# Two-layer trunk: feed-forward, mLSTM, latent attention, Fourier mixing and per-layer embeddings

A Trainium2 kernel in Tile, and a series of changes to it. Each change is traced through the code, then its result is given.

The kernel keeps the residual `h` in SBUF for two layers and runs `ffn`, `mix`, `ffn` and `ple` on it in each. Most weights arrive by DMA through `stream`, which splits each chunk into a high and a low part (`whi`, `wlo`), and `mm3` adds three matmuls per product. PSUM is eight banks, four under tag "ps" and four under tag "pm", and ScalarE and VectorE copy results out to SBUF tiles whose tags in `mix` mostly have the slot counts of `SLOTS`. In `mix` the TensorE order is fixed by `tc.manual_schedule`, and the generator `filler` inserts projection matmuls between the mLSTM steps. All semaphores are generated from tile reads and writes, and a tile's slot is reused once its last reader is done.

## The inputs

The reference program's inputs, by name, type and shape:

~~~text
x: float32 [1, 512, 1024]
p: float32 [2, 1, 512, 256]
positions: int32 [1, 512]
ffn1_norm: float32 [2, 1024]
ffn1_w_gate: float32 [2, 1024, 2816]
ffn1_w_up: float32 [2, 1024, 2816]
ffn1_w_down: float32 [2, 2816, 1024]
mix_norm: float32 [2, 1024]
w_in: float32 [2, 1024, 1744]
mla_q_norm: float32 [2, 384]
mla_w_uq: float32 [2, 384, 768]
mla_kv_norm: float32 [2, 256]
mla_w_ukv: float32 [2, 256, 1024]
mlstm_conv_w: float32 [2, 5, 256]
mlstm_conv_b: float32 [2, 256]
mlstm_w_q: float32 [2, 4, 64, 64]
mlstm_w_k: float32 [2, 4, 64, 64]
mlstm_i_bias: float32 [2, 2, 4]
mlstm_f_bias: float32 [2, 2, 4]
mlstm_head_norm: float32 [2, 256]
mlstm_skip: float32 [2, 256]
fnet_w: float32 [2, 4, 64, 64]
fnet_b: float32 [2, 256]
w_out: float32 [2, 1024, 1024]
ffn2_norm: float32 [2, 1024]
ffn2_w_gate: float32 [2, 1024, 2816]
ffn2_w_up: float32 [2, 1024, 2816]
ffn2_w_down: float32 [2, 2816, 1024]
ple_gate_norm: float32 [2, 1024]
ple_w_gate: float32 [2, 1024, 1024]
ple_w_proj: float32 [2, 256, 1024]
ple_post_norm: float32 [2, 1024]
final_norm: float32 [1024]
~~~

## The kernel

This version passes the check below.

~~~python
import math
from contextlib import ExitStack
import numpy as np
import concourse.bass as bass
import concourse.tile as tile
from concourse import mybir
from concourse._compat import with_exitstack
F32 = mybir.dt.float32
F32R = mybir.dt.float32r
I32 = mybir.dt.int32
AF = mybir.ActivationFunctionType
ALU = mybir.AluOpType
AX = mybir.AxisListType
P = 128
L = 2
D = 1024
T = 512
NT = T // P
NK = D // P
DFF = 2816
NF = DFF // P
QL = 384
KVL = 256
NH = 4
PLE = 256
EPS = 1e-6
HALF = T // 2
FILL = (1, 1, 1, 1, 1, 1, 1, 1)
FILS = (0, 0, 0, 0)
NB = HALF + 2
CHUNK = 8 * P
MLA_SCALE = (128 + 64) ** -0.5
_G = {}
_off = 0
for _n, _w in (("ffn1", 8), ("mix", 8), ("ffn2", 8), ("pleg", 8), ("post", 8), ("qn", 3), ("kvn", 2),
               ("cw", 10), ("cb", 2), ("hn", 2), ("skip", 2), ("fb", 2), ("ifb", 16)):
    _G[_n] = (_off, _w)
    _off += _w
GW = _off
NG = L * GW + 8
C_ID = 0
C_ID2 = C_ID + P
C_DFT = C_ID2 + 64
C_INV = C_DFT + 2 * P
C_SGN = C_INV + 1
C_N = C_SGN + 1
TWO_PI = 2.0 * math.pi
_c1 = math.floor(TWO_PI * 2 ** 9) / 2 ** 9
_c2 = math.floor((TWO_PI - _c1) * 2 ** 21) / 2 ** 21
_c3 = TWO_PI - _c1 - _c2
CH = {}
_n = 0
def _chunks(name, count):
    global _n
    CH[name] = _n
    _n += count
_chunks("f1gu", 2 * NF)
_chunks("f1d", NF)
_chunks("inN", 3)
_chunks("inT", 10)
_chunks("inF", 2)
_chunks("small", 1)
_chunks("ukvv", 1)
_chunks("uqr", 1)
_chunks("ukq", NH)
_chunks("out", 8)
_chunks("f2gu", 2 * NF)
_chunks("f2d", NF)
_chunks("proj", 2)
_chunks("gate", 8)
NCH = _n
@with_exitstack
def trunk(ctx: ExitStack, tc, xT, pT, pos, W, gains, cst, dftc, out):
    nc = tc.nc
    pools = lambda name, bufs, **kw: ctx.enter_context(tc.tile_pool(name=name, bufs=bufs, **kw))
    cp = pools("cp", 1)
    hp = pools("hp", 1)
    xp = pools("xp", 1)
    wp = pools("wp", 3)
    sp = pools("sp", 2)
    ps = pools("ps", 4, space=bass.MemoryType.PSUM)
    def bank(tag="ps"):
        return ps.tile([P, T], F32, tag=tag, name=tag)
    mm = nc.tensor.matmul
    V, S, G = nc.vector, nc.scalar, nc.gpsimd
    gv = cp.tile([P, NG], F32, name="gv")
    nc.scalar.dma_start(gv, gains)
    cs = cp.tile([P, C_N], F32, name="cs")
    ident = cs[:, C_ID:C_ID + P]
    ones = cp.tile([P, 1], F32, name="ones")
    V.memset(ones, 1.0)
    identr = cp.tile([P, P], F32R, name="identr")
    ident2 = cp.tile([P, 64], F32R, name="ident2")
    mask = cp.tile([P, 2 * P], F32R, name="mask")
    def late_constants():
        S.copy(identr, ident)
        S.copy(ident2, cs[:, C_ID2:C_ID2 + 64])
        m = sp.tile([P, T], F32, tag="sq", name="m", bufs=1)[:, 0:2 * P]
        V.memset(m, 0.0)
        for d in range(2):
            b = m[:, d * P:(d + 1) * P]
            sgn = 1 if d == 0 else -1
            G.affine_select(b, b, pattern=[[sgn, P]], compare_op=ALU.is_ge, fill=-1e30, base=0, channel_multiplier=-sgn)
        S.copy(mask, m)
    def gcol(l, name, i=0):
        o, _ = _G[name]
        c = l * GW + o + i
        return gv[:, c:c + 1]
    def lo_of(lo, x, hi):
        V.tensor_tensor(lo, x, hi.bitcast(F32), op=ALU.subtract)
    def split(hi, lo, x):
        S.copy(hi, x)
        lo_of(lo, x, hi)
    ahead = {}
    def stream(l, c, width=CHUNK):
        if (l, c) in ahead:
            return ahead.pop((l, c))
        raw = wp.tile([P, width], F32, tag="wraw", name="wraw", bufs=3)
        nc.sync.dma_start(raw, W[l, c, :, 0:width])
        hi = wp.tile([P, width], F32R, tag="whi", name="whi")
        lo = wp.tile([P, width], F32R, tag="wlo", name="wlo")
        split(hi, lo, raw)
        return hi, lo
    def mm3(o, wh, wl, xh, xl, first, last):
        mm(o, wh, xh, start=first, stop=False)
        mm(o, wh, xl, start=False, stop=False)
        mm(o, wl, xh, start=False, stop=last)
    def rsqrt(y, v, n):
        s = sp.tile([P, n], I32, tag="rs_i", name="rs_i")
        V.tensor_single_scalar(s, v.bitcast(I32), 1, op=ALU.arith_shift_right)
        g = sp.tile([P, n], I32, tag="rs_g", name="rs_g")
        V.tensor_scalar(g, s, -1.0, 1597463007.0, op0=ALU.mult, op1=ALU.add)
        g = g.bitcast(F32)
        for i in range(3):
            a = sp.tile([P, n], F32, tag="rs_a", name="rs_a")
            V.scalar_tensor_tensor(a, g, -0.5, g, op0=ALU.mult, op1=ALU.mult)
            V.tensor_tensor(a, a, v, op=ALU.mult)
            t = y if i == 2 else sp.tile([P, n], F32, tag="rs_y", name="rs_y")
            V.scalar_tensor_tensor(t, a, 1.5, g, op0=ALU.add, op1=ALU.mult)
            g = t
    class Norm:
        def __init__(self, n):
            self.n, self.acc = n, None
        def add(self, x):
            if self.acc is None:
                self.acc = sp.tile([P, T], F32, tag="sqacc", name="sqacc")
                S.activation(self.acc, x, AF.Square)
            else:
                sq = sp.tile([P, T], F32, tag="sq", name="sq", bufs=1)
                S.activation(sq, x, AF.Square)
                V.tensor_tensor(self.acc, self.acc, sq, op=ALU.add)
        def tok(self):
            pt = bank("pm")
            for c in range(NT):
                mm(pt[:, c:c + 1], self.acc[:, c * P:(c + 1) * P], ones, start=True, stop=True)
            var = sp.tile([P, NT], F32, tag="var", name="var")
            V.tensor_scalar(var, pt[:, 0:NT], 1.0 / self.n, EPS, op0=ALU.mult, op1=ALU.add)
            r = sp.tile([P, NT], F32, tag="rtok", name="rtok", bufs=4)
            rsqrt(r, var, NT)
            return r
        def bc(self, r, scale=1.0):
            pb = bank("pm")
            for c in range(NT):
                mm(pb[:, c * P:(c + 1) * P], r[:, c:c + 1].to_broadcast([P, P]), ident, start=True, stop=True)
            rb = sp.tile([P, T], F32, tag="rbc", name="rbc", bufs=3)
            S.activation(rb, pb, AF.Copy, scale=scale)
            return rb
    cosT = cp.tile([P, T], F32, name="cosT")
    sinT = cp.tile([P, T], F32, name="sinT")
    def rope_tables():
        def tile(tag, dt=F32, bufs=None):
            return sp.tile([P, T], dt, tag=tag, name="rope", bufs=bufs)
        pi = tile("sq", I32, 1)
        nc.scalar.dma_start(pi, pos)
        r = tile("rbc", bufs=3)
        V.tensor_copy(r, pi)
        V.tensor_scalar(r, r, cs[:, C_INV:C_INV + 1], None, op0=ALU.mult)
        k = tile("rbc", bufs=3)
        V.tensor_scalar(k, r, 1.0 / TWO_PI, None, op0=ALU.mult)
        big = 1.5 * 2.0 ** 23
        V.tensor_scalar(k, k, big, None, op0=ALU.add)
        V.tensor_scalar(k, k, -big, None, op0=ALU.add)
        k1 = tile("sqacc")
        big1 = 1.5 * 2.0 ** 34
        V.tensor_scalar(k1, k, big1, None, op0=ALU.add)
        V.tensor_scalar(k1, k1, -big1, None, op0=ALU.add)
        k0 = tile("sqacc")
        V.tensor_tensor(k0, k, k1, op=ALU.subtract)
        for m, cc in ((k1, _c1), (k0, _c1), (k1, _c2), (k0, _c2), (k, _c3)):
            V.scalar_tensor_tensor(r, m, -cc, r, op0=ALU.mult, op1=ALU.add)
        V.tensor_scalar(r, r, math.pi, -math.pi, op0=ALU.min, op1=ALU.max)
        sn = tile("sq", bufs=1)
        S.activation(sn, r, AF.Sin)
        S.activation(r, r, AF.Sin, scale=0.5)
        V.tensor_scalar(sinT, sn, cs[:, C_SGN:C_SGN + 1], None, op0=ALU.mult)
        V.tensor_tensor(r, r, r, op=ALU.mult)
        V.tensor_scalar(cosT, r, -2.0, 1.0, op0=ALU.mult, op1=ALU.add)
    h = hp.tile([P, NK, T], F32, name="h")
    class Stage:
        def __init__(self, g):
            self.g, self.norm = g, Norm(D)
            self.hi, self.lo = [None] * NK, [None] * NK
        def chunk(self, m, norm=True):
            xh = xp.tile([P, T], F32R, tag="xh", name="xh", bufs=NK)
            S.activation(xh, h[:, m], AF.Copy, scale=self.g(m))
            xl = xp.tile([P, T], F32R, tag="xl", name="xl", bufs=NK)
            V.scalar_tensor_tensor(xl, h[:, m], self.g(m), xh.bitcast(F32), op0=ALU.mult, op1=ALU.subtract)
            self.hi[m], self.lo[m] = xh, xl
            if norm:
                self.norm.add(h[:, m])
        def tok(self):
            self.rt = self.norm.tok()
        def bc(self):
            self.rb = self.norm.bc(self.rt)
    def blocks(o, hi, lo, st, base=0):
        for k in range(NK):
            b = slice((base + k) * P, (base + k + 1) * P)
            mm3(o, hi[:, b], lo[:, b], st.hi[k], st.lo[k], k == 0, k == NK - 1)
    def ffn(l, cgu, cd, st, nxt, first=False):
        with tc.tile_pool(name="ap", bufs=2) as ap:
            acts, todo = [], []
            ready = 2 if first else 0
            def gated(pg, pu):
                t = ap.tile([P, T], F32, tag="t", name="t")
                V.tensor_tensor(t, pg, st.rb, op=ALU.mult)
                S.activation(t, t, AF.Silu)
                a = ap.tile([P, T], F32, tag="a", name="a")
                V.tensor_tensor(a, pu, t, op=ALU.mult)
                ah = ap.tile([P, T], F32R, tag="ah", name="ah", bufs=NF)
                al = ap.tile([P, T], F32R, tag="al", name="al", bufs=NF)
                split(ah, al, a)
                acts.append((ah, al))
            for f in range(NF):
                ps2 = []
                for i in range(2):
                    wh, wl = stream(l, cgu + 2 * f + i)
                    ps2.append(bank("pm" if i else "ps"))
                    blocks(ps2[i], wh, wl, st)
                    if 2 * f + i == ready:
                        st.tok()
                    if 2 * f + i == ready + 1:
                        st.bc()
                todo.append(ps2)
                if 2 * f + 1 > ready:
                    for x in todo:
                        gated(*x)
                    todo = []
                if first and f == 3:
                    late_constants()
                    rope_tables()
            cur, at = None, -1
            for m in range(NK):
                py = bank("pm" if m % 2 else "ps")
                for f in range(NF):
                    b = m * NF + f
                    if b // 8 != at:
                        at = b // 8
                        cur = stream(l, cd + at)
                    c = slice((b % 8) * P, (b % 8 + 1) * P)
                    mm3(py, cur[0][:, c], cur[1][:, c], acts[f][0], acts[f][1], f == 0, f == NF - 1)
                y = ap.tile([P, T], F32, tag="t", name="t")
                V.tensor_tensor(y, py, st.rb, op=ALU.mult)
                V.scalar_tensor_tensor(h[:, m], y, 0.5, h[:, m], op0=ALU.mult, op1=ALU.add)
                nxt.chunk(m)
    def mix(l, st, nxt):
        with tc.tile_pool(name="mp", bufs=1) as mp, tc.manual_schedule(engines={mybir.EngineType.PE}):
            SLOTS = {"t2": 5, "tm": 3, "w1": 6, "sx": 4, "cx": 4, "m": 6, "hs": 2, "lat": 10}
            def t2(name, tag="t2", dt=F32):
                return mp.tile([P, T], dt, tag=tag, name=name, bufs=SLOTS[tag])
            def pair(name, tag):
                return t2(name + "h", tag, F32R), t2(name + "l", tag, F32R)
            def xpair():
                return (xp.tile([P, T], F32R, tag="xh", name="xh", bufs=NK),
                        xp.tile([P, T], F32R, tag="xl", name="xl", bufs=NK))
            def inT(i, tag="ps"):
                wh, wl = stream(l, CH["inT"] + i)
                pt = bank(tag)
                blocks(pt, wh, wl, st)
                return pt
            ys = [None] * NK
            def tokens(first, n, width, after=()):
                per = -(-NK // n)
                pns = [bank() for _ in range(NT)]
                for k in range(NK):
                    if k % per == 0:
                        wh, wl = stream(l, first + k // per, width * min(per, NK - k))
                    b = slice((k % per) * width, (k % per + 1) * width)
                    for c in range(NT):
                        ts = slice(c * P, (c + 1) * P)
                        xh, xl, pn = st.hi[k][:, ts], st.lo[k][:, ts], pns[c][:, 0:width]
                        mm(pn, xh, wh[:, b], start=k == 0, stop=False)
                        mm(pn, xh, wl[:, b], start=False, stop=False)
                        mm(pn, xl, wh[:, b], start=False, stop=k == NK - 1)
                    if k in after:
                        after[k]()
                return pns
            va = mp.tile([P, NT, NH, 65], F32, name="va")
            V.memset(va[:, :, :, 64:65], 1.0)
            g16 = mp.tile([P, NT, 16], F32, name="g16")
            o = l * GW + _G["ifb"][0]
            pns = tokens(CH["inN"], 3, 272, {3: st.tok, 6: st.bc})
            pmx = [inT(j, "pm") for j in range(2)]
            for c in range(NT):
                V.scalar_tensor_tensor(g16[:, c], pns[c][:, 256:272], st.rt[:, c:c + 1], gv[:, o:o + 16],
                                       op0=ALU.mult, op1=ALU.add)
                S.activation(va[:, c, :, 0:64], pns[c][:, 0:256].rearrange("p (h d) -> p h d", d=64), AF.Copy,
                             scale=st.rt[:, c:c + 1])
            plat = [inT(4), inT(5)]
            f8 = g16[:, :, 8:16]
            na = mp.tile([P, NT, 8], F32, name="na")
            V.scalar_tensor_tensor(na, f8, -1.0, f8, op0=ALU.mult, op1=ALU.min)
            S.activation(na, na, AF.Exp)
            S.activation(na, na, AF.Ln, bias=1.0)
            gp = mp.tile([P, NT, 2, 2, 32], F32, name="gp")
            V.memset(gp, 0.0)
            V.tensor_copy(gp[:, :, 0, :, 0:4], g16[:, :, 0:8].rearrange("p c (d h) -> p c d h", d=2))
            for d in range(2):
                V.scalar_tensor_tensor(gp[:, :, 1, d, 0:4], f8[:, :, 4 * d:4 * d + 4], 0.0, na[:, :, 4 * d:4 * d + 4],
                                       op0=ALU.min, op1=ALU.subtract)
            def row(name):
                return t2(name, "w1")[0:64]
            zrow = row("zrow")[:, 0:P]
            V.memset(zrow, 0.0)
            pq = bank("pm")
            for c in range(NT):
                nc.tensor.transpose(pq[:, c * P:(c + 1) * P], gp[:, c].rearrange("p q d h -> p (q d h)"), ident)
            iT, lfT = row("iT"), row("lfT")
            S.copy(iT, pq[0:64])
            S.copy(lfT, pq[64:128])
            mT, bT = row("mT"), row("bT")
            for d in range(2):
                q = slice(32 * d, 32 * d + 32)
                v = slice(None) if d == 0 else slice(None, None, -1)
                V.tensor_tensor_scan(mT[q, v], lfT[q, v], iT[q, v], 0.0, op0=ALU.add, op1=ALU.max)
                for c in range(NT):
                    bc, lc = bT[q, c * P:(c + 1) * P], lfT[q, c * P:(c + 1) * P]
                    V.tensor_tensor_scan(bc[:, v], zrow[q], lc[:, v], 0.0, op0=ALU.add, op1=ALU.add)
            mprev = mp.tile([64, NT], F32, name="mprev")
            V.memset(mprev, 0.0)
            m3 = mT.rearrange("p (c t) -> p c t", t=P)
            b3 = bT.rearrange("p (c t) -> p c t", t=P)
            V.tensor_copy(mprev[0:32, 1:NT], m3[0:32, 0:NT - 1, P - 1])
            V.tensor_copy(mprev[32:64, 0:NT - 1], m3[32:64, 1:NT, 0])
            blm = mp.tile([64, NT], F32, name="blm")
            V.tensor_tensor(blm[0:32], b3[0:32, :, P - 1], m3[0:32, :, P - 1], op=ALU.subtract)
            V.tensor_tensor(blm[32:64], b3[32:64, :, 0], m3[32:64, :, 0], op=ALU.subtract)
            dec = mp.tile([64, NT], F32, name="dec")
            V.tensor_tensor(dec, blm, mprev, op=ALU.add)
            S.activation(dec, dec, AF.Exp)
            qhl = mp.tile([P, T], F32R, name="qhl")
            rhl = mp.tile([P, T], F32R, name="rhl")
            qa, qb = t2("qa"), t2("qb")
            V.tensor_tensor(iT, iT, bT, op=ALU.subtract)
            V.tensor_tensor(bT, bT, mT, op=ALU.subtract)
            for z, d in ((iT, qhl), (bT, rhl)):
                S.copy(d[0:64], z)
                lo_of(d[64:128], z, d[0:64])
            V.tensor_scalar(qb[0:64], mT, -1.0, None, op0=ALU.mult)
            for q, z, w in ((qa, iT, blm), (qb[64:128], bT, mprev)):
                V.tensor_tensor(q[0:64].rearrange("p (c t) -> p c t", t=P), z.rearrange("p (c t) -> p c t", t=P),
                                w.unsqueeze(2).to_broadcast([64, NT, P]), op=ALU.add)
            cols = []
            for n, z in ((1, qa), (2, qb)):
                pq = bank("pm")
                w = 64 * n
                for c in range(NT):
                    nc.tensor.transpose(pq[:, c * w:(c + 1) * w], z[0:w, c * P:(c + 1) * P], ident[0:w, 0:w])
                src = pq[:, 0:NT * w].rearrange("p (c a d h) -> p c a d h", a=n, d=2, h=32)[:, :, :, :, 0:4]
                for a in range(n):
                    dst = mp.tile([P, NT, 2, 4], F32, name="col%d%d" % (n, a))
                    S.activation(dst, src[:, :, a], AF.Exp)
                    cols.append(dst)
            wsN, emN, wstN = cols
            pd = bank("pm")
            for j in range(4):
                for e in range(2):
                    r = 32 * (j // 2) + 2 * (j % 2) + e
                    mm(pd[64 * e:64 * e + 64, 4 * j:4 * j + 4], ident[0:64, r:r + 1].to_broadcast([64, 64]), dec,
                       start=True, stop=True)
            decN = mp.tile([P, 4, NT], F32, name="decN")
            V.tensor_copy(decN, pd[:, 0:16].rearrange("p (j c) -> p j c", c=NT))
            plat += [inT(6), inT(7)]
            xc, xcs, sg = [], [], []
            for j in range(2):
                mx = t2("mx")
                V.tensor_tensor(mx, pmx[j], st.rb, op=ALU.mult)
                acc = t2("cacc")
                V.tensor_scalar(acc, mx, gcol(l, "cw", 2 * 2 + j), None, op0=ALU.mult)
                for i in (0, 1, 3, 4):
                    a, b = max(0, 2 - i), T - max(0, i - 2)
                    V.scalar_tensor_tensor(acc[:, a:b], mx[:, a + i - 2:b + i - 2], gcol(l, "cw", 2 * i + j), acc[:, a:b],
                                           op0=ALU.mult, op1=ALU.add)
                x1 = t2("xc", "sx")
                S.activation(x1, acc, AF.Silu, bias=gcol(l, "cb", j))
                hl = pair("xc", "cx")
                split(hl[0], hl[1], x1)
                V.tensor_scalar(x1, x1, gcol(l, "skip", j), None, op0=ALU.mult)
                xc.append(x1)
                xcs.append(hl)
            swh, swl = stream(l, CH["small"], 768)
            qT, kT, kN = [], [], []
            for j in range(2):
                for i, dst in ((0, qT), (1, kT)):
                    b = slice((2 * i + j) * P, (2 * i + j + 1) * P)
                    pt = bank("pm")
                    mm3(pt, swh[:, b], swl[:, b], xcs[j][0], xcs[j][1], True, True)
                    r = t2("qk", "m")
                    if i == 0:
                        S.activation(r, pt, AF.Copy, scale=0.125)
                    else:
                        S.copy(r, pt)
                    dst.append(r)
                b = slice((2 + j) * P, (3 + j) * P)
                pt = bank("pm")
                for c in range(NT):
                    ts = slice(c * P, (c + 1) * P)
                    mm3(pt[:, ts], xcs[j][0][:, ts], xcs[j][1][:, ts], swh[:, b], swl[:, b], True, True)
                r = t2("kN", "m")
                S.copy(r, pt)
                kN.append(r)
            def latent_in(pts, nm, fs):
                for pt in pts:
                    f = t2("lat")
                    V.tensor_tensor(f, pt, st.rb, op=ALU.mult)
                    nm.add(f)
                    fs.append(f)
            def latent_out(fs, rb, gname):
                out = []
                for j, f in enumerate(fs):
                    V.scalar_tensor_tensor(f, f, gcol(l, gname, j), rb, op0=ALU.mult, op1=ALU.mult)
                    out.append(pair("lat", "lat"))
                    split(*out[j], f)
                return out
            def rope(src):
                rot = t2("rot")
                for q in range(4):
                    nc.scalar.dma_start(rot[32 * q:32 * q + 32], src[32 * (q ^ 1):32 * (q ^ 1) + 32])
                V.tensor_tensor(src, src, cosT, op=ALU.mult)
                V.tensor_tensor(rot, rot, sinT, op=ALU.mult)
                V.tensor_tensor(src, src, rot, op=ALU.add)
                hl = pair("rope", "w1")
                split(*hl, src)
                return hl
            nk, fk = Norm(KVL), []
            latent_in(plat[0:2], nk, fk)
            rk = nk.tok()
            kr = t2("kr")
            V.tensor_tensor(kr, plat[2], st.rb, op=ALU.mult)
            krh, krl = rope(kr)
            ck = latent_out(fk, nk.bc(rk), "kvn")
            zs, nq, fq = [pair("z%d" % i, "lat") for i in range(2)], Norm(QL), []
            def filler():
                wf = [stream(l, CH["inF"] + i) for i in range(2)]
                for c in range(NT):
                    pn = bank()
                    ts = slice(c * P, (c + 1) * P)
                    for k in range(NK):
                        b = slice((k % 4) * 256, (k % 4 + 1) * 256)
                        wh, wl = wf[k // 4]
                        xh, xl = st.hi[k][:, ts], st.lo[k][:, ts]
                        mm(pn[:, 0:256], xh, wh[:, b], start=k == 0, stop=False)
                        mm(pn[:, 0:256], xh, wl[:, b], start=False, stop=False)
                        mm(pn[:, 0:256], xl, wh[:, b], start=False, stop=k == NK - 1)
                    zh, zl = (z[:, (c % 2) * 256:(c % 2 + 1) * 256] for z in zs[c // 2])
                    S.activation(zh, pn[:, 0:256], AF.Copy, scale=st.rt[:, c:c + 1])
                    V.scalar_tensor_tensor(zl, pn[:, 0:256], st.rt[:, c:c + 1], zh.bitcast(F32),
                                           op0=ALU.mult, op1=ALU.subtract)
                    yield
                latent_in(plat[3:4], nq, fq)
                for i in (8, 9):
                    latent_in([inT(i)], nq, fq)
                    yield
                for i in (2, 3):
                    s = t2("sg", "sx")
                    V.tensor_tensor(s, inT(i), st.rb, op=ALU.mult)
                    sg.append(s)
                    yield
            fill = filler()
            Cst = [mp.tile([P, NT, 2, 65], F32, name="cst%d" % j) for j in range(2)]
            for d in range(2):
                order = (0, 1, 2) if d == 0 else (3, 2, 1)
                for j in range(2):
                    kw = t2("kw", "tm").rearrange("p (c h e) -> p c h e", c=NT, h=2)
                    V.tensor_tensor(kw, kN[j].rearrange("p (c h e) -> p c h e", c=NT, h=2),
                                    wsN[:, :, d, 2 * j:2 * j + 2].unsqueeze(3).to_broadcast([P, NT, 2, 64]), op=ALU.mult)
                    pu = bank("pm")
                    if FILS[2 * d + j]:
                        next(fill, None)
                    for i, c in enumerate(order):
                        for e in range(2):
                            mm(pu[64 * e:64 * e + 64, 65 * i:65 * i + 65], kw[:, c, e], va[:, c, 2 * j + e],
                               start=True, stop=True)
                    step = 1 if d == 0 else -1
                    for i, c in enumerate(order):
                        u = pu[:, 65 * i:65 * i + 65]
                        if i == 0:
                            V.tensor_copy(Cst[j][:, c + step, d], u)
                        else:
                            V.scalar_tensor_tensor(Cst[j][:, c + step, d], Cst[j][:, c, d],
                                                   decN[:, 2 * d + j, c:c + 1], u, op0=ALU.mult, op1=ALU.add)
            hs = [t2("hs", "hs") for _ in range(2)]
            for hd in range(NH):
                j, e = hd // 2, hd % 2
                er = slice(64 * e, 64 * e + 64)
                pS = bank("pm")
                for c in range(NT):
                    ts = slice(c * P, (c + 1) * P)
                    mm(pS[:, ts], kT[j][er, ts], qT[j][er, ts], start=True, stop=True)
                hN = mp.tile([P, 2, NT, 65], F32, tag="hN", name="hN", bufs=2)
                for d in range(2):
                    pr = bank("pm")
                    one = ident2[:, 32 * d + hd:32 * d + hd + 1].to_broadcast([P, P])
                    mm(pr, one, rhl, start=True, stop=False)
                    for c in range(NT):
                        ts = slice(c * P, (c + 1) * P)
                        mm(pr[:, ts], qhl[:, ts], one, start=False, stop=False)
                    mm(pr, identr, mask[:, d * P:(d + 1) * P].unsqueeze(1).to_broadcast([P, NT, P]), start=False, stop=True)
                    if FILL[2 * hd + d]:
                        next(fill, None)
                    E = t2("E", "tm")
                    S.activation(E, pr, AF.Exp)
                    V.tensor_tensor(E, E, pS, op=ALU.mult)
                    po = bank("pm")
                    for c in range(NT):
                        mm(po[:, 65 * c:65 * c + 65], E[:, c * P:(c + 1) * P], va[:, c, hd], start=True, stop=True)
                    cc = (1, 2, 3) if d == 0 else (0, 1, 2)
                    for c in cc:
                        mm(po[:, 260 + 65 * (c - cc[0]):260 + 65 * (c - cc[0]) + 65], qT[j][er, c * P:(c + 1) * P],
                           Cst[j][er, c, d], start=True, stop=True)
                    ti = t2("ti", "tm")[:, 0:195].rearrange("p (c v) -> p c v", v=65)
                    V.tensor_tensor(ti, po[:, 260:455].rearrange("p (c v) -> p c v", v=65),
                                    wstN[:, cc[0]:cc[0] + 3, d, hd].unsqueeze(2).to_broadcast([P, 3, 65]), op=ALU.mult)
                    pi3 = po[:, 0:260].rearrange("p (c v) -> p c v", v=65)
                    V.tensor_tensor(hN[:, d, cc[0]:cc[0] + 3], pi3[:, cc[0]:cc[0] + 3], ti, op=ALU.add)
                    lone = 0 if d == 0 else 3
                    S.copy(hN[:, d, lone], pi3[:, lone])
                den = sp.tile([P, 2, NT], F32, tag="den", name="den")
                V.scalar_tensor_tensor(den, hN[:, :, :, 64], -1.0, hN[:, :, :, 64], op0=ALU.mult, op1=ALU.max)
                V.tensor_tensor(den, den, emN[:, :, :, hd].rearrange("p c d -> p d c"), op=ALU.max)
                V.reciprocal(den, den)
                V.tensor_tensor(hN[:, :, :, 0:64], hN[:, :, :, 0:64], den.unsqueeze(3).to_broadcast([P, 2, NT, 64]),
                                op=ALU.mult)
                V.tensor_tensor(hs[j].rearrange("p (c e d) -> p c e d", c=NT, e=2)[:, :, e], hN[:, 0, :, 0:64],
                                hN[:, 1, :, 0:64], op=ALU.add)
            for _ in fill:
                pass
            dh, dl = [], []
            for i in range(2):
                raw = wp.tile([P, NT * NB], F32, tag="wraw", name="wraw", bufs=3)
                nc.sync.dma_start(raw, dftc[i])
                a = wp.tile([P, NT * NB], F32R, tag="whi", name="whi")
                b = wp.tile([P, NT * NB], F32R, tag="wlo", name="wlo")
                split(a, b, raw)
                dh.append(a)
                dl.append(b)
            fw = mp.tile([P, 2 * P], F32, name="fw")
            nc.sync.dma_start(fw, W[l, CH["small"], :, 512:768])
            pm = bank()
            for j in range(2):
                for i in range(2):
                    b = slice((2 * j + i) * P, (2 * j + i + 1) * P)
                    mm(pm[:, b], cs[:, C_DFT + i * P:C_DFT + (i + 1) * P], fw[:, j * P:(j + 1) * P], start=True, stop=True)
            mh, ml = pair("m", "w1")
            split(mh, ml, pm)
            for j in range(2):
                E2 = []
                for i in range(2):
                    mb = slice((2 * j + i) * P, (2 * j + i + 1) * P)
                    pu = bank()
                    for c in range(NT):
                        b = slice(c * NB, (c + 1) * NB)
                        zb = slice((c % 2) * 256 + j * P, (c % 2) * 256 + (j + 1) * P)
                        zh, zl = zs[c // 2]
                        mm3(pu[:, 0:NB], zh[:, zb], zl[:, zb], dh[i][:, b], dl[i][:, b], c == 0, c == NT - 1)
                    uh, ul = pair("u", "w1")
                    split(uh[:, 0:NB], ul[:, 0:NB], pu[:, 0:NB])
                    pe = bank()
                    mm3(pe[:, 0:NB], mh[:, mb], ml[:, mb], uh[:, 0:NB], ul[:, 0:NB], True, True)
                    E2.append(pe)
                os = t2("os")
                S.copy(os[:, 0:NB], E2[1][:, 0:NB])
                y = t2("yf")
                fb = gcol(l, "fb", j)
                V.scalar_tensor_tensor(y[:, 0:HALF + 1], E2[0][:, 0:HALF + 1], fb, os[:, 0:HALF + 1],
                                       op0=ALU.add, op1=ALU.subtract)
                V.scalar_tensor_tensor(y[:, T - 1:HALF:-1], E2[0][:, 1:HALF], fb, os[:, 1:HALF],
                                       op0=ALU.add, op1=ALU.add)
                ys[6 + j] = pair("y", "cx")
                split(*ys[6 + j], y)
            rq = nq.tok()
            for s in sg:
                S.activation(s, s, AF.Sigmoid)
            cq = latent_out(fq, nq.bc(rq, MLA_SCALE), "qn")
            for j in range(2):
                h4 = hs[j].rearrange("p (g d) -> p g d", d=64)
                hv = t2("hv", "tm")
                S.activation(hv, hs[j], AF.Square)
                ssq = sp.tile([P, 2 * NT], F32, tag="ssq", name="ssq")
                V.tensor_reduce(ssq, hv.rearrange("p (g d) -> p g d", d=64), axis=AX.X, op=ALU.add)
                V.tensor_scalar(ssq, ssq, 1.0 / 64, EPS, op0=ALU.mult, op1=ALU.add)
                rr = sp.tile([P, 2 * NT], F32, tag="rr", name="rr")
                rsqrt(rr, ssq, 2 * NT)
                V.tensor_tensor(h4, h4, rr.unsqueeze(2).to_broadcast([P, 2 * NT, 64]), op=ALU.mult)
                pt = bank("pm")
                for c in range(NT):
                    nc.tensor.transpose(pt[:, c * P:(c + 1) * P], hs[j][:, c * P:(c + 1) * P], ident)
                y = t2("ym", "tm")
                V.scalar_tensor_tensor(y, pt, gcol(l, "hn", j), xc[j], op0=ALU.mult, op1=ALU.add)
                V.tensor_tensor(y, y, sg[j], op=ALU.mult)
                ys[4 + j] = pair("y", "sx")
                split(*ys[4 + j], y)
            def up(wh, wl, base, src):
                pt = bank()
                for j in range(len(src)):
                    b = slice((base + j) * P, (base + j + 1) * P)
                    mm3(pt, wh[:, b], wl[:, b], src[j][0], src[j][1], j == 0, j == len(src) - 1)
                return pt
            def ups(hd):
                wh, wl = stream(l, CH["ukq"] + hd, 640)
                k, q = xpair(), xpair()
                split(*k, up(wh, wl, 0, ck))
                split(*q, up(wh, wl, 2, cq))
                return k, q
            def rotary():
                wh, wl = stream(l, CH["uqr"], 768)
                for i in range(2):
                    f = t2("f")
                    S.copy(f, up(wh, wl, 3 * i, cq))
                    yield rope(f)
            def values():
                wh, wl = stream(l, CH["ukvv"])
                for c in range(NT):
                    pt = bank()
                    ts = slice(c * P, (c + 1) * P)
                    for j in range(2):
                        b = slice(j * T, (j + 1) * T)
                        mm3(pt, ck[j][0][:, ts], ck[j][1][:, ts], wh[:, b], wl[:, b], j == 0, j == 1)
                    v = xpair()
                    split(*v, pt)
                    yield v
            def scores(hd, k, q):
                (kh, kl), (qh, ql) = k, q
                er = slice(64 * (hd % 2), 64 * (hd % 2) + 64)
                Ps = []
                for c in range(NT):
                    ts = slice(c * P, (c + 1) * P)
                    pS = bank("pm")
                    mm3(pS, qh[:, ts], ql[:, ts], kh, kl, True, False)
                    q2, l2 = (z[er, ts] for z in qr[hd // 2])
                    mm(pS, q2, krh[er], start=False, stop=False)
                    mm(pS, q2, krl[er], start=False, stop=False)
                    mm(pS, l2, krh[er], start=False, stop=True)
                    mx = sp.tile([P, 1], F32, tag="mxs", name="mxs", bufs=4)
                    V.tensor_reduce(mx, pS, axis=AX.X, op=ALU.max, negate=True)
                    pr = t2("prob", "m")
                    sm = sp.tile([P, 1], F32, tag="sms", name="sms", bufs=4)
                    S.activation(pr, pS, AF.Exp, bias=mx, accum_out=sm)
                    V.reciprocal(sm, sm)
                    dg = mp.tile([P, P], F32, tag="dg", name="dg", bufs=NT)
                    V.tensor_scalar(dg, ident, sm, None, op0=ALU.mult)
                    Ps.append((pr, dg))
                return Ps
            def weighted(hd, Ps):
                py = bank()
                for kt in range(NT):
                    pt = bank()
                    for c in range(NT):
                        pr, dg = Ps[c]
                        mm(pt[:, c * P:(c + 1) * P], pr[:, kt * P:(kt + 1) * P], dg, start=True, stop=True)
                    ph, pl = pair("p", "t2")
                    split(ph, pl, pt)
                    b = slice(hd * P, (hd + 1) * P)
                    mm3(py, vs[kt][0][:, b], vs[kt][1][:, b], ph, pl, kt == 0, kt == NT - 1)
                ys[hd] = pair("y", "lat")
                split(*ys[hd], py)
            kq = ups(0)
            qr = list(rotary())
            vs = list(values())
            prev = scores(0, *kq)
            for hd in range(1, NH):
                cur = scores(hd, *ups(hd))
                weighted(hd - 1, prev)
                prev = cur
            weighted(NH - 1, prev)
            for m in range(NK):
                wh, wl = stream(l, CH["out"] + m)
                po = bank("pm" if m % 2 else "ps")
                ks = (6, 7, 4, 5, 0, 1, 2, 3)
                for i, k in enumerate(ks):
                    b = slice(k * P, (k + 1) * P)
                    mm3(po, wh[:, b], wl[:, b], ys[k][0], ys[k][1], i == 0, i == NK - 1)
                V.tensor_tensor(h[:, m], h[:, m], po, op=ALU.add)
                nxt.chunk(m)
    def ple(l, st, nxt):
        with tc.tile_pool(name="pp", bufs=2) as pp:
            raw = wp.tile([P, 2 * T], F32, tag="wraw", name="wraw", bufs=3)
            nc.sync.dma_start(raw, pT[l])
            ph = wp.tile([P, 2 * T], F32R, tag="whi", name="whi")
            pl = wp.tile([P, 2 * T], F32R, tag="wlo", name="wlo")
            split(ph, pl, raw)
            nm = Norm(D)
            es = []
            wj = None
            for m in range(NK):
                if m % 4 == 0:
                    wj = stream(l, CH["proj"] + m // 4)
                pe = bank("pm" if m % 2 else "ps")
                for j in range(2):
                    b = slice((2 * (m % 4) + j) * P, (2 * (m % 4) + j + 1) * P)
                    mm3(pe, wj[0][:, b], wj[1][:, b], ph[:, j * T:(j + 1) * T], pl[:, j * T:(j + 1) * T], j == 0, j == 1)
                if m == 3:
                    st.tok()
                if m == 6:
                    st.bc()
                e = pp.tile([P, T], F32, tag="e", name="e", bufs=NK)
                S.copy(e, pe)
                nm.add(e)
                es.append(e)
            pgs = []
            for m in range(NK):
                gh, gl = stream(l, CH["gate"] + m)
                pgs.append(bank("pm" if m % 2 else "ps"))
                blocks(pgs[m], gh, gl, st)
                if m == 0:
                    r = nm.tok()
                if m == 1:
                    rb = nm.bc(r)
                for i in ((), (0, 1), (m,))[min(m, 2)]:
                    V.scalar_tensor_tensor(es[i], es[i], gcol(l, "post", i), rb, op0=ALU.mult, op1=ALU.mult)
                    t = pp.tile([P, T], F32, tag="t", name="t")
                    V.tensor_tensor(t, pgs[i], st.rb, op=ALU.mult)
                    S.activation(t, t, AF.Sigmoid)
                    V.tensor_tensor(t, t, es[i], op=ALU.mult)
                    V.tensor_tensor(h[:, i], h[:, i], t, op=ALU.add)
                    nxt(i)
    def stage(l, name):
        return Stage(lambda m: gcol(l, name, m))
    st = stage(0, "ffn1")
    for m in range(NK):
        nc.scalar.dma_start(h[:, m], xT[:, m])
        st.chunk(m, norm=False)
        if m in (0, 2, 4):
            c = CH["f1gu"] + m // 2
            ahead[0, c] = stream(0, c)
    nc.scalar.dma_start(cs, cst)
    for m in range(NK):
        st.norm.add(h[:, m])
    for l in range(L):
        s_mix, s_f2, s_pl = stage(l, "mix"), stage(l, "ffn2"), stage(l, "pleg")
        ffn(l, CH["f1gu"], CH["f1d"], st, s_mix, l == 0)
        mix(l, s_mix, s_f2)
        ffn(l, CH["f2gu"], CH["f2d"], s_f2, s_pl)
        if l + 1 < L:
            st = stage(l + 1, "ffn1")
            ple(l, s_pl, st.chunk)
        else:
            nm = Norm(D)
            ple(l, s_pl, lambda m: nm.add(h[:, m]))
            rb = nm.bc(nm.tok())
            for m in range(NK):
                V.scalar_tensor_tensor(h[:, m], h[:, m], gv[:, L * GW + m:L * GW + m + 1], rb, op0=ALU.mult, op1=ALU.mult)
                (nc.sync if m % 2 else nc.scalar).dma_start(out[:, m], h[:, m])
def _lhs(w):
    k, m = w.shape
    return w.reshape(k // P, P, m // P, P).transpose(2, 1, 0, 3).reshape(m // P, P, k)
def _rhs(w):
    k, n = w.shape
    return w.reshape(k // P, P, n).transpose(1, 0, 2).reshape(P, -1)
def _cols(v):
    return v.reshape(-1, P).T
def _pack(a):
    W = np.zeros((L, NCH, P, CHUNK), np.float32)
    gains = np.zeros((P, NG), np.float32)
    for l in range(L):
        def put(name, i, blk):
            W[l, CH[name] + i, :, :blk.shape[1]] = blk
        for n in ("1", "2"):
            g, u = _lhs(a[f"ffn{n}_w_gate"][l]), _lhs(a[f"ffn{n}_w_up"][l])
            for f in range(NF):
                put(f"f{n}gu", 2 * f, g[f])
                put(f"f{n}gu", 2 * f + 1, u[f])
            d = _lhs(a[f"ffn{n}_w_down"][l]).reshape(NK, P, NF, P).transpose(1, 0, 2, 3).reshape(P, NF, CHUNK)
            for f in range(NF):
                put(f"f{n}d", f, d[:, f])
        w = a["w_in"][l]
        o = np.cumsum([0, QL, KVL, 64, 256, 256, 256, 16, 256])
        cq, ckv, kr, mx, mv, mo, mif, fin = (w[:, o[i]:o[i + 1]] for i in range(8))
        r = _rhs(np.concatenate([mv, mif], 1))
        put("inN", 0, r[:, 0:816])
        put("inN", 1, r[:, 816:1632])
        put("inN", 2, r[:, 1632:])
        tiles = _lhs(np.concatenate([mx, mo, ckv, kr, kr, cq], 1))
        for i in range(10):
            put("inT", i, tiles[i])
        r = _rhs(fin)
        put("inF", 0, r[:, :CHUNK])
        put("inF", 1, r[:, CHUNK:])
        w = a["mla_w_uq"][l].reshape(QL, NH, 192)
        w = np.concatenate([w[:, :, 128:].reshape(QL, 256), w[:, :, :128].reshape(QL, 512)], 1)
        t = _lhs(w)
        put("uqr", 0, np.concatenate([t[0], t[1]], 1))
        w = a["mla_w_ukv"][l].reshape(KVL, NH, 256)
        tk = _lhs(w[:, :, :128].reshape(KVL, 512))
        for hd in range(NH):
            put("ukq", hd, np.concatenate([tk[hd], t[2 + hd]], 1))
        put("ukvv", 0, _rhs(w[:, :, 128:].reshape(KVL, 512)))
        for i, n in enumerate(("mlstm_w_q", "mlstm_w_k", "fnet_w")):
            for hd in range(NH):
                e = 64 * (hd % 2)
                c = (2 * i + hd // 2) * P + e
                W[l, CH["small"], e:e + 64, c:c + 64] = a[n][l][hd]
        t = _lhs(a["w_out"][l])
        for m in range(NK):
            put("out", m, t[m])
        t = _lhs(a["ple_w_proj"][l])
        for i in range(2):
            put("proj", i, np.concatenate(list(t[4 * i:4 * i + 4]), 1))
        t = _lhs(a["ple_w_gate"][l])
        for m in range(NK):
            put("gate", m, t[m])
        for n, v in (("ffn1", a["ffn1_norm"][l]), ("mix", a["mix_norm"][l]), ("ffn2", a["ffn2_norm"][l]),
                     ("pleg", a["ple_gate_norm"][l]), ("post", a["ple_post_norm"][l]), ("qn", a["mla_q_norm"][l]),
                     ("kvn", a["mla_kv_norm"][l]), ("cw", a["mlstm_conv_w"][l].reshape(-1)),
                     ("cb", a["mlstm_conv_b"][l]), ("hn", a["mlstm_head_norm"][l]), ("skip", a["mlstm_skip"][l]),
                     ("fb", a["fnet_b"][l])):
            c, w = _G[n]
            gains[:, l * GW + c:l * GW + c + w] = _cols(v)
        c, w = _G["ifb"]
        gains[:, l * GW + c:l * GW + c + w] = np.concatenate(
            [a["mlstm_i_bias"][l].reshape(-1), a["mlstm_f_bias"][l].reshape(-1)])[None]
    gains[:, L * GW:] = _cols(a["final_norm"])
    return W, gains
def _constants():
    cst = np.zeros((P, C_N), np.float64)
    cst[:, C_ID:C_ID + P] = np.eye(P)
    cst[:, C_ID2:C_ID2 + 64] = np.tile(np.eye(64), (2, 1))
    j = np.arange(64)
    a = 2 * np.pi * ((j[:, None] * j[None]) % 64) / 64
    for i, f in enumerate((np.cos(a), np.sin(a))):
        for e in (0, 64):
            cst[e:e + 64, C_DFT + i * P + e:C_DFT + i * P + e + 64] = f / math.sqrt(64 * T)
    inv = np.float32(1.0) / np.power(10000.0, np.arange(0, 64, 2) / 64).astype(np.float32)
    p = np.arange(P)
    cst[:, C_INV] = inv[p % 32]
    cst[:, C_SGN] = np.where(p % 64 < 32, -1, 1)
    t, f = np.arange(T), np.arange(NB)
    a = 2 * np.pi * ((t[:, None] * f[None]) % T) / T
    dft = np.stack([_rhs(np.cos(a)), _rhs(np.sin(a))]).astype(np.float32)
    return cst.astype(np.float32), dft
def kernel(**inputs):
    import concourse.bacc as _bacc
    import concourse.tile as _tile
    from concourse.bass_utils import run_bass_kernel_spmd as _run
    a = {k: np.asarray(v) for k, v in inputs.items()}
    W, gains = _pack(a)
    cst, dft = _constants()
    arrays = {
        "xT": np.ascontiguousarray(a["x"][0].T.reshape(NK, P, T).transpose(1, 0, 2)),
        "pT": np.ascontiguousarray(a["p"][:, 0].transpose(0, 2, 1).reshape(L, 2, P, T).transpose(0, 2, 1, 3)
                                   .reshape(L, P, 2 * T)),
        "pos": np.ascontiguousarray(np.broadcast_to(a["positions"][0][None], (P, T))),
        "W": W, "gains": gains, "cst": cst, "dftc": dft,
    }
    nc = _bacc.Bacc("TRN2", target_bir_lowering=False, num_devices=1)
    args = [nc.dram_tensor(f"in_{n}", v.shape, mybir.dt.from_np(v.dtype), kind="ExternalInput").ap()
            for n, v in arrays.items()]
    args.append(nc.dram_tensor("out_0", (P, NK, T), F32, kind="ExternalOutput").ap())
    with _tile.TileContext(nc) as tc:
        trunk(tc, *args)
    r = _run(nc, [{f"in_{n}": v for n, v in arrays.items()}], core_ids=[0])
    got = np.asarray(r.results[0]["out_0"])
    return np.ascontiguousarray(got.transpose(1, 0, 2).reshape(D, T).T)[None]
~~~

## The check

Each version is built for the chip and then run in the instruction-level simulator with its race detector on. The run must end, and the outputs must be finite and agree with the reference within bounds. A version can fail by a data race (a PSUM bank conflict among them), a semaphore race, a deadlock, NaN or inf, wrong values, a read of memory that it has not written, or a refusal by the build. The simulator fills memory that was never written with NaN and refuses most reads of bytes that still belong to an earlier tile. Tile gives a tile its slot at its first write; tiles of one tag take their slots in the order in which the code first writes them, while other ready work may be reordered; a deadlock over slots is found when the kernel is built.

## Change 1, to the kernel above

~~~diff
--- before.py
+++ after.py
@@ -560,7 +560,7 @@
                 for i in range(2):
                     b = slice((2 * j + i) * P, (2 * j + i + 1) * P)
                     mm(pm[:, b], cs[:, C_DFT + i * P:C_DFT + (i + 1) * P], fw[:, j * P:(j + 1) * P], start=True, stop=True)
-            mh, ml = pair("m", "w1")
+            mh, ml = pair("m", "lat")
             split(mh, ml, pm)
             for j in range(2):
                 E2 = []
@@ -572,7 +572,7 @@
                         zb = slice((c % 2) * 256 + j * P, (c % 2) * 256 + (j + 1) * P)
                         zh, zl = zs[c // 2]
                         mm3(pu[:, 0:NB], zh[:, zb], zl[:, zb], dh[i][:, b], dl[i][:, b], c == 0, c == NT - 1)
-                    uh, ul = pair("u", "w1")
+                    uh, ul = pair("u", "lat")
                     split(uh[:, 0:NB], ul[:, 0:NB], pu[:, 0:NB])
                     pe = bank()
                     mm3(pe[:, 0:NB], mh[:, mb], ml[:, mb], uh[:, 0:NB], ul[:, 0:NB], True, True)
~~~

The pairs mh, ml and uh, ul move from the "w1" tag to the "lat" tag, whose slot count stays at ten. Two things are to be checked: whether mh and ml keep their contents until the last matmul into pe has read them, and whether "lat" can give every uh and ul a slot while ck, zs, mh and ml are live.

`split(mh, ml, pm)` writes the pair once, and `mm3(pe[:, 0:NB], mh[:, mb], ml[:, mb], ...)` reads it for all four `(j, i)`. A slot is released only after the last reader, here the `pe` of `j` = 1, `i` = 1, so the contents hold throughout, and the two slots stay taken.

"lat" has ten slots. `latent_out(fk, ...)` wrote two pairs, `ck`, read later by `ups` and `values`: four. `zs` is two pairs, read by every `pu`: eight. `mh` and `ml` make ten. The first `uh` is the eleventh tile.

`S.copy` into `uh` therefore waits for a release. The first `pe` waits for `uh` and `ul`. `tc.manual_schedule` keeps TensorE in written order, so every later matmul stands behind that `pe`: the `pu` of `j` = 1 that would release `zs`, the last `pe` that would release `mh` and `ml`, and the `up` and `values` matmuls that would release `ck`. All ten slots wait on the tile that waits on them, so the build ends in deadlock.

Verdict: it deadlocks.

Result: the version deadlocked.

~~~text
DeadlockException: Deadlock detected!
Tile whi_3946 (needed by I-3948, InstTensorCopy from kernel.py::112) is waiting for a slot of tag 'whi' (without tag= or offset=, a tile's tag is its name) of pool 'wp' (bufs=3); all of that tag's slots are held by whi_3666, whi_3672, whi_3915.
Tile wraw_4252 (needed by I-4253, InstDMACopy from kernel.py::119) is waiting for a slot of tag 'wraw' (without tag= or offset=, a tile's tag is its name) of pool 'wp' (bufs=3); all of that tag's slots are held by wraw_3944, wraw_3998, wraw_4108.
Tile uh_3700 (needed by I-3702, InstTensorCopy from kernel.py::112) is waiting for a slot of tag 'lat' of pool 'mp' (bufs=10); all of that tag's slots are held by lath_3113, lath_3118, latl_3114, latl_3119, mh_3683, ml_3684, z0h_3122, z0l_3123, z1h_3124, z1l_3125.
[cut]
~~~

## Change 2, to the kernel above

~~~diff
--- before.py
+++ after.py
@@ -25,8 +25,6 @@
 PLE = 256
 EPS = 1e-6
 HALF = T // 2
-FILL = (1, 1, 1, 1, 1, 1, 1, 1)
-FILS = (0, 0, 0, 0)
 NB = HALF + 2
 CHUNK = 8 * P
 MLA_SCALE = (128 + 64) ** -0.5
@@ -263,7 +261,7 @@
                 V.scalar_tensor_tensor(h[:, m], y, 0.5, h[:, m], op0=ALU.mult, op1=ALU.add)
                 nxt.chunk(m)
     def mix(l, st, nxt):
-        with tc.tile_pool(name="mp", bufs=1) as mp, tc.manual_schedule(engines={mybir.EngineType.PE}):
+        with tc.tile_pool(name="mp", bufs=1) as mp:
             SLOTS = {"t2": 5, "tm": 3, "w1": 6, "sx": 4, "cx": 4, "m": 6, "hs": 2, "lat": 10}
             def t2(name, tag="t2", dt=F32):
                 return mp.tile([P, T], dt, tag=tag, name=name, bufs=SLOTS[tag])
@@ -418,12 +416,14 @@
                 r = t2("kN", "m")
                 S.copy(r, pt)
                 kN.append(r)
-            def latent_in(pts, nm, fs):
+            def latent_in(pts, width):
+                nm, fs = Norm(width), []
                 for pt in pts:
                     f = t2("lat")
                     V.tensor_tensor(f, pt, st.rb, op=ALU.mult)
                     nm.add(f)
                     fs.append(f)
+                return nm, fs
             def latent_out(fs, rb, gname):
                 out = []
                 for j, f in enumerate(fs):
@@ -441,41 +441,12 @@
                 hl = pair("rope", "w1")
                 split(*hl, src)
                 return hl
-            nk, fk = Norm(KVL), []
-            latent_in(plat[0:2], nk, fk)
+            nk, fk = latent_in(plat[0:2], KVL)
             rk = nk.tok()
             kr = t2("kr")
             V.tensor_tensor(kr, plat[2], st.rb, op=ALU.mult)
             krh, krl = rope(kr)
             ck = latent_out(fk, nk.bc(rk), "kvn")
-            zs, nq, fq = [pair("z%d" % i, "lat") for i in range(2)], Norm(QL), []
-            def filler():
-                wf = [stream(l, CH["inF"] + i) for i in range(2)]
-                for c in range(NT):
-                    pn = bank()
-                    ts = slice(c * P, (c + 1) * P)
-                    for k in range(NK):
-                        b = slice((k % 4) * 256, (k % 4 + 1) * 256)
-                        wh, wl = wf[k // 4]
-                        xh, xl = st.hi[k][:, ts], st.lo[k][:, ts]
-                        mm(pn[:, 0:256], xh, wh[:, b], start=k == 0, stop=False)
-                        mm(pn[:, 0:256], xh, wl[:, b], start=False, stop=False)
-                        mm(pn[:, 0:256], xl, wh[:, b], start=False, stop=k == NK - 1)
-                    zh, zl = (z[:, (c % 2) * 256:(c % 2 + 1) * 256] for z in zs[c // 2])
-                    S.activation(zh, pn[:, 0:256], AF.Copy, scale=st.rt[:, c:c + 1])
-                    V.scalar_tensor_tensor(zl, pn[:, 0:256], st.rt[:, c:c + 1], zh.bitcast(F32),
-                                           op0=ALU.mult, op1=ALU.subtract)
-                    yield
-                latent_in(plat[3:4], nq, fq)
-                for i in (8, 9):
-                    latent_in([inT(i)], nq, fq)
-                    yield
-                for i in (2, 3):
-                    s = t2("sg", "sx")
-                    V.tensor_tensor(s, inT(i), st.rb, op=ALU.mult)
-                    sg.append(s)
-                    yield
-            fill = filler()
             Cst = [mp.tile([P, NT, 2, 65], F32, name="cst%d" % j) for j in range(2)]
             for d in range(2):
                 order = (0, 1, 2) if d == 0 else (3, 2, 1)
@@ -484,8 +455,6 @@
                     V.tensor_tensor(kw, kN[j].rearrange("p (c h e) -> p c h e", c=NT, h=2),
                                     wsN[:, :, d, 2 * j:2 * j + 2].unsqueeze(3).to_broadcast([P, NT, 2, 64]), op=ALU.mult)
                     pu = bank("pm")
-                    if FILS[2 * d + j]:
-                        next(fill, None)
                     for i, c in enumerate(order):
                         for e in range(2):
                             mm(pu[64 * e:64 * e + 64, 65 * i:65 * i + 65], kw[:, c, e], va[:, c, 2 * j + e],
@@ -515,8 +484,6 @@
                         ts = slice(c * P, (c + 1) * P)
                         mm(pr[:, ts], qhl[:, ts], one, start=False, stop=False)
                     mm(pr, identr, mask[:, d * P:(d + 1) * P].unsqueeze(1).to_broadcast([P, NT, P]), start=False, stop=True)
-                    if FILL[2 * hd + d]:
-                        next(fill, None)
                     E = t2("E", "tm")
                     S.activation(E, pr, AF.Exp)
                     V.tensor_tensor(E, E, pS, op=ALU.mult)
@@ -542,8 +509,14 @@
                                 op=ALU.mult)
                 V.tensor_tensor(hs[j].rearrange("p (c e d) -> p c e d", c=NT, e=2)[:, :, e], hN[:, 0, :, 0:64],
                                 hN[:, 1, :, 0:64], op=ALU.add)
-            for _ in fill:
-                pass
+            zs = [pair("z%d" % i, "lat") for i in range(2)]
+            pns = tokens(CH["inF"], 2, 256)
+            for c in range(NT):
+                pn = pns[c]
+                zh, zl = (z[:, (c % 2) * 256:(c % 2 + 1) * 256] for z in zs[c // 2])
+                S.activation(zh, pn[:, 0:256], AF.Copy, scale=st.rt[:, c:c + 1])
+                V.scalar_tensor_tensor(zl, pn[:, 0:256], st.rt[:, c:c + 1], zh.bitcast(F32),
+                                       op0=ALU.mult, op1=ALU.subtract)
             dh, dl = [], []
             for i in range(2):
                 raw = wp.tile([P, NT * NB], F32, tag="wraw", name="wraw", bufs=3)
@@ -560,7 +533,7 @@
                 for i in range(2):
                     b = slice((2 * j + i) * P, (2 * j + i + 1) * P)
                     mm(pm[:, b], cs[:, C_DFT + i * P:C_DFT + (i + 1) * P], fw[:, j * P:(j + 1) * P], start=True, stop=True)
-            mh, ml = pair("m", "w1")
+            mh, ml = pair("m", "lat")
             split(mh, ml, pm)
             for j in range(2):
                 E2 = []
@@ -587,9 +560,16 @@
                                        op0=ALU.add, op1=ALU.add)
                 ys[6 + j] = pair("y", "cx")
                 split(*ys[6 + j], y)
+            plat += [inT(8), inT(9)]
+            nq, fq = latent_in(plat[3:6], QL)
+            po = [inT(2)]
             rq = nq.tok()
-            for s in sg:
+            po += [inT(3)]
+            for j in range(2):
+                s = t2("sg", "sx")
+                V.tensor_tensor(s, po[j], st.rb, op=ALU.mult)
                 S.activation(s, s, AF.Sigmoid)
+                sg.append(s)
             cq = latent_out(fq, nq.bc(rq, MLA_SCALE), "qn")
             for j in range(2):
                 h4 = hs[j].rearrange("p (g d) -> p g d", d=64)
~~~

Manual PE scheduling and filler are removed; the inF projection becomes a tokens call after the head loop, the query latents and sg follow the Fourier block, and mh, ml move to "lat". Two things are to be checked: whether the four pns banks of tokens can all be granted in "ps" given plat[3]'s later read, and whether "lat" holds ck, zs, mh and ml together.

`plat[3]` is now read by `latent_in(plat[3:6], QL)`, after the Fourier block, so one of four "ps" banks stays taken and `tokens` finds three; `plat[0]` to `plat[2]` are read before the head loop. `pns[0]`, `pns[1]` and `pns[2]` take the three, and `pns[3]` waits. TensorE is no longer held to written order, so the waiting matmuls do not stop ready ones. Both inF chunks fit in the three "whi" slots, so `pns[0]` can run all eight `k`, 24 matmuls. Its `zh` and `zl` reads free the bank, and `pns[3]` takes it. Afterwards `pm`, `pu` and `pe` pass through the three banks, each `pu` freed by its `split` and each `pe` by `os` or `y`.

In "lat", `ck` is four tiles, `zs` four, `mh` and `ml` two: ten of ten. `uh` and `ul` stay in "w1", where `krh`, `krl` leave four of six. The six `cq` tiles come after the last reads of `zs`, `mh` and `ml`, and join `ck` for ten.

Verdict: it passes the check.

Result: the version passed the check.

## Change 3, on top of change 2

~~~diff
--- before.py
+++ after.py
@@ -510,9 +510,17 @@
                 V.tensor_tensor(hs[j].rearrange("p (c e d) -> p c e d", c=NT, e=2)[:, :, e], hN[:, 0, :, 0:64],
                                 hN[:, 1, :, 0:64], op=ALU.add)
             zs = [pair("z%d" % i, "lat") for i in range(2)]
-            pns = tokens(CH["inF"], 2, 256)
+            wf = [stream(l, CH["inF"] + i) for i in range(2)]
             for c in range(NT):
-                pn = pns[c]
+                pn = bank()
+                ts = slice(c * P, (c + 1) * P)
+                for k in range(NK):
+                    b = slice((k % 4) * 256, (k % 4 + 1) * 256)
+                    wh, wl = wf[k // 4]
+                    xh, xl = st.hi[k][:, ts], st.lo[k][:, ts]
+                    mm(pn[:, 0:256], xh, wh[:, b], start=k == 0, stop=False)
+                    mm(pn[:, 0:256], xh, wl[:, b], start=False, stop=False)
+                    mm(pn[:, 0:256], xl, wh[:, b], start=False, stop=k == NK - 1)
                 zh, zl = (z[:, (c % 2) * 256:(c % 2 + 1) * 256] for z in zs[c // 2])
                 S.activation(zh, pn[:, 0:256], AF.Copy, scale=st.rt[:, c:c + 1])
                 V.scalar_tensor_tensor(zl, pn[:, 0:256], st.rt[:, c:c + 1], zh.bitcast(F32),
@@ -533,7 +541,7 @@
                 for i in range(2):
                     b = slice((2 * j + i) * P, (2 * j + i + 1) * P)
                     mm(pm[:, b], cs[:, C_DFT + i * P:C_DFT + (i + 1) * P], fw[:, j * P:(j + 1) * P], start=True, stop=True)
-            mh, ml = pair("m", "lat")
+            mh, ml = pair("m", "w1")
             split(mh, ml, pm)
             for j in range(2):
                 E2 = []
@@ -560,7 +568,39 @@
                                        op0=ALU.add, op1=ALU.add)
                 ys[6 + j] = pair("y", "cx")
                 split(*ys[6 + j], y)
-            plat += [inT(8), inT(9)]
+            def latent_in(pts, width):
+                nm, fs = Norm(width), []
+                for pt in pts:
+                    f = t2("lat")
+                    V.tensor_tensor(f, pt, st.rb, op=ALU.mult)
+                    nm.add(f)
+                    fs.append(f)
+                return nm, fs
+            def latent_out(fs, rb, gname):
+                out = []
+                for j, f in enumerate(fs):
+                    V.scalar_tensor_tensor(f, f, gcol(l, gname, j), rb, op0=ALU.mult, op1=ALU.mult)
+                    out.append(pair("lat", "lat"))
+                    split(*out[j], f)
+                return out
+            def rope(src):
+                rot = t2("rot")
+                for q in range(4):
+                    nc.scalar.dma_start(rot[32 * q:32 * q + 32], src[32 * (q ^ 1):32 * (q ^ 1) + 32])
+                V.tensor_tensor(src, src, cosT, op=ALU.mult)
+                V.tensor_tensor(rot, rot, sinT, op=ALU.mult)
+                V.tensor_tensor(src, src, rot, op=ALU.add)
+                hl = pair("rope", "w1")
+                split(*hl, src)
+                return hl
+            nk, fk = latent_in(plat[0:2], KVL)
+            plat += [inT(8)]
+            rk = nk.tok()
+            plat += [inT(9)]
+            kr = t2("kr")
+            V.tensor_tensor(kr, plat[2], st.rb, op=ALU.mult)
+            krh, krl = rope(kr)
+            ck = latent_out(fk, nk.bc(rk), "kvn")
             nq, fq = latent_in(plat[3:6], QL)
             po = [inT(2)]
             rq = nq.tok()
~~~

The inF projection accumulates one pn at a time, mh and ml return to "w1", and the key-value latent and rope block is repeated after the Fourier block with its helpers redefined. Two things are to be checked: whether the second krh, krl and ck get slots in "w1" and "lat", and whether "ps" can supply pn, pm, pu and pe while plat[0:4] await their last reads.

`krh`, `krl` and `ck` are rebound by the repeated block, and `scores`, `ups` and `values` run after it, so the first set has no reader beyond its own `split` and frees its slots. "w1" then has `mh`, `ml`, and at most two `u` pairs, six of six; the second `krh`, `krl` follow as `u` pairs are released. In "lat", four `zs` and four second `ck` make eight, and `cq` follows the last `zs` read. Slots suffice there.

"ps" has four banks. `plat[0]` to `plat[3]` occupy all of them, and now each has a reader after the Fourier block: `latent_in(plat[0:2], KVL)` again, the second `kr` multiply, and `latent_in(plat[3:6], QL)`. So the first `pn` waits for one of those reads.

Each such read writes an `f` or `kr` in tag "t2". Tiles of a tag are first written in code order, and `os` and `yf` of the Fourier block precede them in "t2". `os` reads a `pe`, which needs `uh` from `pu`, which needs `zs`, which is written from `pn`. `pn` waits for the bank, and the bank waits for `pn`: deadlock.

Verdict: it deadlocks.

Result: the version deadlocked.

~~~text
DeadlockException: Deadlock detected!
Tile ps_3412 (needed by I-3413, InstMatmult from kernel.py::521) is waiting for a slot of tag 'ps' (without tag= or offset=, a tile's tag is its name) of pool 'ps' (bufs=4); all of that tag's slots are held by ps_2764, ps_2795, ps_2908, ps_2939.
Tile whi_3528 (needed by I-3530, InstTensorCopy from kernel.py::110) is waiting for a slot of tag 'whi' (without tag= or offset=, a tile's tag is its name) of pool 'wp' (bufs=3); all of that tag's slots are held by whi_3402, whi_3408, whi_3522.
Tile wraw_3787 (needed by I-3788, InstDMACopy from kernel.py::117) is waiting for a slot of tag 'wraw' (without tag= or offset=, a tile's tag is its name) of pool 'wp' (bufs=3); all of that tag's slots are held by wraw_3526, wraw_3654, wraw_3711.
[cut]
~~~
